# A change to a kernel

A Trainium2 kernel in Tile. Each change is traced through the code before it is run; then its result is given, and at the end why.

## The inputs

From the reference program:

~~~python
D_MODEL = 1024
BATCH = 1
SEQ = 1024
DEPTH = 2
MEM_LEN = 256
CHUNK = 64
NORM_EPS = 1e-6
GLA_HEADS = 4
GLA_DK = 64
GLA_DV = 96
GLA_RANK = 16
GLA_GATE_NORMALIZER = 16.0
GDN_HEADS = 4
GDN_DK = 96
GDN_DV = 96
GDN_CONV = 5
XA_HEADS = 4
XA_DH = 64
GLA_W = GLA_HEADS * GLA_DV
GDN_W = GDN_HEADS * GDN_DV
XA_W = XA_HEADS * XA_DH
MIX_W = GLA_W + GDN_W + XA_W
GDN_QKV_W = 2 * GDN_HEADS * GDN_DK + GDN_W
IN_SIZES = (
    GLA_HEADS * GLA_DK,
    GLA_HEADS * GLA_DK,
    GLA_W,
    GLA_W,
    2 * GLA_RANK,
    GDN_QKV_W,
    GDN_W,
    2 * GDN_HEADS,
    2 * GDN_HEADS,
    XA_W,
    XA_W,
)
IN_W = sum(IN_SIZES)
kernel_name = "hymba_gla_gdn_memxattn_encoder"
_drawn_inputs = setup_inputs
def setup_inputs(seed: int = 0) -> dict:
    key = jax.random.key(seed)
    ks = jax.random.split(key, 20)
    f32 = jnp.float32
    x = jax.random.normal(ks[0], (BATCH, SEQ, D_MODEL), f32)
    mem = jax.random.normal(ks[1], (BATCH, MEM_LEN, D_MODEL), f32)
    norm_w = 1.0 + 0.02 * jax.random.normal(ks[2], (DEPTH, D_MODEL), f32)
    w_in = jax.random.normal(ks[3], (DEPTH, D_MODEL, IN_W), f32) * D_MODEL ** -0.5
    gla_w2 = jax.random.normal(ks[4], (DEPTH, 2, GLA_RANK, GLA_HEADS * GLA_DK), f32) * GLA_RANK ** -0.5
    gla_b = 0.1 * jax.random.normal(ks[5], (DEPTH, 2, GLA_HEADS * GLA_DK), f32)
    gla_norm_w = 1.0 + 0.02 * jax.random.normal(ks[6], (DEPTH, GLA_DV), f32)
    gdn_conv_w = jax.random.normal(ks[7], (DEPTH, GDN_QKV_W, GDN_CONV), f32) * GDN_CONV ** -0.5
    gdn_a_log = jnp.log(jax.random.uniform(ks[8], (DEPTH, 2, GDN_HEADS), f32, 1.0, 16.0))
    dt = jnp.exp(jax.random.uniform(ks[9], (DEPTH, 2, GDN_HEADS), f32,
                                    math.log(1e-3), math.log(1e-1)))
    gdn_dt_bias = dt + jnp.log(-jnp.expm1(-dt))
    gdn_norm_w = 1.0 + 0.02 * jax.random.normal(ks[10], (DEPTH, GDN_DV), f32)
    mem_norm_w = 1.0 + 0.02 * jax.random.normal(ks[11], (DEPTH, D_MODEL), f32)
    xa_w_kv = jax.random.normal(ks[12], (DEPTH, D_MODEL, 2 * XA_W), f32) * D_MODEL ** -0.5
    xa_norm_w = 1.0 + 0.02 * jax.random.normal(ks[13], (DEPTH, XA_DH), f32)
    w_out = jax.random.normal(ks[14], (DEPTH, MIX_W, D_MODEL), f32) * MIX_W ** -0.5
    final_norm_w = 1.0 + 0.02 * jax.random.normal(ks[15], (D_MODEL,), f32)
    return {"x": x, "mem": mem, "norm_w": norm_w, "w_in": w_in, "gla_w2": gla_w2, "gla_b": gla_b,
            "gla_norm_w": gla_norm_w, "gdn_conv_w": gdn_conv_w, "gdn_a_log": gdn_a_log,
            "gdn_dt_bias": gdn_dt_bias, "gdn_norm_w": gdn_norm_w, "mem_norm_w": mem_norm_w,
            "xa_w_kv": xa_w_kv, "xa_norm_w": xa_norm_w, "w_out": w_out, "final_norm_w": final_norm_w}
def setup_inputs(seed=0):
    import zlib
    import numpy as np
    out = dict(_drawn_inputs(seed))
    spreads = {}
    factors = {'gla_b': 2.705,
     'gla_norm_w': 5.671,
     'gdn_norm_w': 6.135,
     'mem_norm_w': 5.153,
     'xa_norm_w': 7.341,
     'final_norm_w': 2.86}
    for name, (base, spread) in spreads.items():
        noise = np.random.default_rng([zlib.crc32(name.encode()), seed]).standard_normal(out[name].shape)
        drawn = base * np.exp(spread * noise) if base else spread * noise
        out[name] = __import__('jax').numpy.asarray(drawn.astype(out[name].dtype))
    for name, factor in factors.items():
        out[name] = (out[name] * factor).astype(out[name].dtype)
    return out
~~~

## The kernel

This version passes the check below. Parts that the changes do not touch are left out, as marked.

~~~python
import math
import numpy as np
import concourse.bass as bass
import concourse.tile as tile
from concourse import mybir
from concourse.masks import make_identity
F32 = mybir.dt.float32
F32R = mybir.dt.float32r
I32 = mybir.dt.int32
BF16 = mybir.dt.bfloat16
AF = mybir.ActivationFunctionType
ALU = mybir.AluOpType
AX = mybir.AxisListType
MT = bass.MemoryType
P = 128
T = 1024
D = 1024
DEPTH = 2
NT = 8
KT = 8
HEADS = 4
HD = 96
GK = 64
MEM = 256
EPS = 1e-6
IN_W = 3376
C_GQ, C_GK, C_GV, C_GZ, C_LR = 0, 256, 512, 896, 1280
C_QKV, C_DZ, C_DB, C_DA, C_XQ, C_XZ = 1312, 2464, 2848, 2856, 2864, 3120
NEG = -30000.0
FILL = 2300
LAG = 2
PRE_D = 24
INV0 = 20000
INV = 6000
CUT = 30
MIX0 = 4
DEN0 = 3
ORD = (4, 3, 5, 2, 6, 1, 7, 0)
class Kern:
    def __init__(self, tc, a, out):
        self.tc = tc
        self.nc = tc.nc
        self.a = a
        self.out = out
        self.flip = 0
    def pool(self, name, bufs=1, side=None, space=None):
        kw = dict(name=name, bufs=bufs)
        if space is not None:
            kw["space"] = space
        if space is not MT.DRAM:
            kw["reuse_waits"] = "tile"
        if side is not None:
            kw["side"] = side
        cm = self.tc.tile_pool(**kw)
        p = cm.__enter__()
        p_close = lambda: cm.__exit__(None, None, None)
        return p, p_close
    def act(self, out, in_, func=AF.Copy, **kw):
        return self.nc.scalar.activation(out, in_, func, **kw)
    def tt(self, out, a, b, op):
        return self.nc.vector.tensor_tensor(out, a, b, op=op)
    def ptt(self, out, a, b, op):
        return self.nc.gpsimd.tensor_tensor(out, a, b, op=op)
    def pin(self, i):
        self.tc.keep_in_program_order(i)
        return i
    def mat(self, *args, **kw):
        return self.pin(self.nc.tensor.matmul(*args, **kw))
    def tpose(self, *args, **kw):
        return self.pin(self.nc.tensor.transpose(*args, **kw))
    def sigmoid(self, out, x):
        self.act(out, x, AF.Exp, scale=-1.0)
        self.act(out, out, AF.Ln, bias=self.epsb(1.0, out))
        self.act(out, out, AF.Exp, scale=-1.0)
    def evac(self, out, in_):
        self.flip ^= 1
        if self.flip:
            self.act(out, in_)
        else:
            self.nc.vector.tensor_copy(out, in_)
    def rstd(self, out, ss, n, eps=EPS, mul=1.0):
        m2 = 1.0 / (mul * mul)
        self.act(out, ss, AF.Ln, scale=m2 / n, bias=self.epsb(m2 * eps, out))
        self.act(out, out, AF.Exp, scale=-0.5)
    def epsb(self, v, like):
        n = like.shape[0]
        return self.consts[round(v, 12)][0:n, :]
    def setup(self):
        nc = self.nc
        nc.scalar.preload_act_table_set("natural_log_exp_and_others")
        self.C, c0 = self.pool("C", side="left")
        C = self.C
        self.ident = C.tile([P, P], F32, name="ident")
# ... lines 94 to 96 left out
        for v in (EPS, EPS * HD, 1.0):
            key = round(v, 12)
            if key not in self.consts:
                t = C.tile([P, 1], F32, name=f"cst{len(self.consts)}")
                nc.vector.memset(t, v)
                self.consts[key] = t
        self.gB = C.tile([P, P], F32, name="gB")
        self.egc = C.tile([P, NT, 8], F32, name="egc")
        self.ekend = C.tile([P, NT, 8], F32, name="ekend")
        self.dec = C.tile([P, 2, NT, 8], F32, name="dec")
        self.nalog = C.tile([P, 8], F32, name="nalog")
        self.dtb = C.tile([P, 8], F32, name="dtb")
        self.convw = C.tile([P, 9, 5], F32, name="convw")
        self.onw = C.tile([P, KT], F32, name="onw")
        self.M = [C.tile([P, 4, NT, 64], F32, name=f"M{d}") for d in range(2)]
        self.DR, c1 = self.pool("DR", space=MT.DRAM)
        self.PS, c2 = self.pool("PS", space=MT.PSUM)
        self.closers = [c2, c1, c0]
    def psum(self, **bufs):
        p, close = self.pool("PX", space=MT.PSUM)
        self.PX, self.bufs = p, bufs
        return close
    def ps(self, tag, shape):
        tag = self.alias.get(tag, tag)
        if tag == "mm":
            return self.mm(shape)
        return self.PX.tile(shape, F32, tag=tag, name=tag, bufs=self.bufs[tag])
    def mm(self, shape=(P, 512)):
        return self.PS.tile(list(shape), F32, tag="mm", name="mm", bufs=2)
    def tr(self, shape=(P, 4, 128)):
        return self.ps("tr", list(shape))
    def split_w(self, pool, src, shape, tag, bufs):
        hi = pool.tile(shape, F32R, tag=tag + "h", name=tag + "h", bufs=bufs)
        raw = pool.tile(shape, F32, tag=tag + "l", name=tag + "r", bufs=bufs + 1)
        lo = pool.tile(shape, F32R, tag=tag + "l", name=tag + "l", bufs=bufs + 1)
        self.nc.sync.dma_start(raw, src)
        self.act(hi, raw)
        self.ptt(lo, raw, hi.bitcast(F32), ALU.subtract)
        return hi, lo
    def mm3(self, out, ah, al, bh, bl, first, last):
        mm = self.mat
        mm(out, ah, bh, start=first, stop=False)
        mm(out, ah, bl, start=False, stop=False)
        mm(out, al, bh, start=False, stop=last)
    def layer(self, l, xin, xout):
        self.sa, self.sb = ("left", "right") if l % 2 == 0 else ("right", "left")
        self.phase_norm(l, xin)
        self.phase_proj(l)
        self.phase_mix(l, xin, xout)
    def norm_rows(self, x, w_bc, out, junk, ss):
        self.act(junk, x, AF.Square, accum_out=ss)
        self.rstd(ss, ss, x.shape[-1])
        self.nc.vector.scalar_tensor_tensor(out, x, ss[:, 0:1], w_bc, op0=ALU.mult, op1=ALU.mult)
    def phase_norm(self, l, xin):
        nc = self.nc
        a = self.a
        self.Hp, self.closeH = self.pool("H", side=self.sa)
        self.W, self.closeW = self.pool("W", side=self.sa)
        N0, closeN0 = self.pool("N0", side=self.sb)
        self.Hh, self.Hl = [[None, None] for _ in range(4)], [[None, None] for _ in range(4)]
        for h in range(2):
            for k in range(4):
                self.Hh[k][h] = self.Hp.tile([P, 2, 512], F32R, name=f"Hh{k}{h}")
                self.Hl[k][h] = self.Hp.tile([P, 2, 512], F32R, name=f"Hl{k}{h}")
        self.lr_d = self.DR.tile([32, T], F32, tag="lrd", name="lr_d")
        closePX = self.psum(tr=2)
        x0 = N0.tile([P, D], F32, name="x0")
        nw = N0.tile([P, D], F32, name="nw")
        junk = N0.tile([P, D], BF16, name="junk")
        xs = {}
        def load(t):
            xs[t] = x0 if t == ORD[0] else N0.tile([P, D], F32, tag="x", name="x", bufs=3)
            nc.sync.dma_start(xs[t], xin[t])
# ... lines 170 to 174 left out
        for k in range(4):
            hi = N0.tile([P, 2, 432], F32R, name=f"w0h{k}")
            raw = N0.tile([P, 2, 432], F32, tag=f"w0l{k + 1}", name=f"w0r{k}", bufs=1)
            ks = slice(2 * k, 2 * k + 2)
            nc.sync.dma_start(raw[:, :, 48:432], win[:, ks, C_GV:C_GV + 384])
            nc.sync.dma_start(raw[:, :, 0:32], win[:, ks, C_LR:C_LR + 32])
            nc.sync.dma_start(raw[:, :, 32:48], win[:, ks, C_DB:C_DB + 16])
            w0h.append(hi)
            w0r.append(raw)
        self.ba = N0.tile([P, NT, 16], F32, name="ba")
        nc.sync.dma_start(self.convw, a["gdn_conv_w"][l].rearrange("(f p) j -> p f j", p=P))
# ... lines 186 to 190 left out
        self.vg = self.DR.tile([NT, P, 384], F32, tag="vg", name="vg")
        lr_tok = N0.tile([P, NT, 32], F32, name="lr_tok")
        def rows(t):
# ... lines 194 to 196 left out
            ss = N0.tile([P, 1], F32, tag="ss", name="ss", bufs=2)
            self.norm_rows(x, nw, x, junk, ss)
            for g in range(2):
# ... lines 200 to 203 left out
                for j in range(2):
# ... lines 205 to 207 left out
                    self.tt(self.Hl[kp][half][:, :, cs], src,
                            self.Hh[kp][half][:, :, cs].bitcast(F32), ALU.subtract)
        def first(t):
            half, tt = t // 4, t % 4
            cs = slice(tt * 128, tt * 128 + 128)
            p0 = self.mm()
            for kp in range(4):
                for j in range(2):
                    self.mm3(p0[:, 0:432], self.Hh[kp][half][:, j, cs], self.Hl[kp][half][:, j, cs],
                             w0h[kp][:, j, :], w0l[kp][:, j, :], kp + j == 0, kp == 3 and j == 1)
            nc.vector.tensor_copy(self.ba[:, t, :], p0[:, 32:48])
            nc.vector.tensor_copy(lr_tok[:, t, :], p0[:, 0:32])
            v_sb = N0.tile([P, 384], F32, tag="v_sb", name="v_sb", bufs=2)
# ... lines 221 to 224 left out
        for k in range(4):
            self.act(w0h[k], w0r[k])
            lo = N0.tile([P, 2, 432], F32R, tag=f"w0l{k}", name=f"w0l{k}", bufs=1)
            self.tt(lo, w0r[k], w0h[k].bitcast(F32), ALU.subtract)
            w0l.append(lo)
        for t in range(NT):
            if t + 2 < NT:
# ... lines 232 to 238 left out
        for g in range(2):
# ... lines 240 to 242 left out
            lr = N0.tile([32, 4, P], F32, tag="lr", name="lr", bufs=2)
# ... lines 244 to 248 left out
    def gates_a(self, N0):
# ... lines 250 to 256 left out
        def sm(name):
            return N0.tile([P, NT, 8], F32, name=name)
        e = sm("g_e")
        self.act(e, b_, AF.Exp, scale=-1.0)
# ... lines 261 to 266 left out
        self.act(y, y, AF.Exp, scale=-1.0)
# ... lines 268 to 282 left out
    def gates_b(self, N0):
        nc = self.nc
        g, beta = self.g, self.beta
        def tri(name, base, cm, pat):
            t = N0.tile([P, P], F32, name=name)
            nc.gpsimd.memset(t, 0.0)
            for h in range(2):
                s = slice(h * 64, h * 64 + 64)
                nc.gpsimd.memset(t[s, s], 1.0)
                nc.gpsimd.affine_select(
                    out=t[s, s], in_=t[s, s], pattern=[[pat, 64]],
                    compare_op=ALU.is_ge, fill=0.0, base=base, channel_multiplier=cm)
            return t
# ... lines 296 to 300 left out
        for h in range(2):
            t = N0.tile([P, P], F32, name=f"half{h}")
# ... lines 303 to 320 left out
        rows = N0.tile([64, 2, P], F32, name="rows")
        self.act(rows[:, 0, :], pt[0:64, 0, :])
        self.act(rows[:, 1, :], pt[0:64, 0, :], AF.Exp)
        self.gcr_d = self.DR.tile([NT, 8, P], F32, tag="gcr", name="gcr_d")
        self.row_d = self.DR.tile([NT, 8, P], F32, tag="rowd", name="row_d")
        nc.sync.dma_start(self.gcr_d.rearrange("t i c -> (t i) c"), rows[:, 0, :])
        nc.sync.dma_start(self.row_d.rearrange("t i c -> (t i) c"), rows[:, 1, :])
    def start_dense(self, l):
        self.qg = self.DR.tile([2, P, T], F32, tag="qg", name="qg")
        self.kg = self.DR.tile([2, P, T], F32, tag="kg", name="kg")
        self.xq = self.DR.tile([2, P, T], F32, tag="xq", name="xq")
        self.zT = self.DR.tile([8, P, T], F32, tag="zT", name="zT")
# ... lines 333 to 342 left out
        self.dense = self.dense_gen(l, items)
        self.tiles = 0
# ... lines 345 to 347 left out
        split = lambda i: self.split_w(self.W, win[:, :, items[i][0]:items[i][0] + 128], [P, KT, 128], "w", 2)
# ... lines 349 to 367 left out
    def pull(self, ns):
        while ns > 0:
            c = next(self.dense, None)
            if c is None:
                return
            ns -= c
    def upto(self, tiles):
        while self.tiles < tiles:
            next(self.dense)
    def spill(self, dst, func=AF.Copy, scale=1.0):
        st = {}
        def sink(half, ps):
            if half == 0:
                st["s"] = self.W.tile([P, T], F32, tag="sp", name="sp", bufs=1)
            s = st["s"]
            sh = s[:, half * 512:half * 512 + 512]
            if func == AF.Silu:
                self.act(sh, ps)
                g = self.W.tile([P, 512], F32, tag="sg", name="sg", bufs=1)
# ... lines 387 to 393 left out
    def conv_sink(self, f):
        nc = self.nc
        st = {}
        def sink(half, ps):
            if half == 0:
                st["pad"] = pad = self.ST.tile([P, T + 4], F32, tag="pad", name="pad", bufs=2)
                st["acc"] = self.ST.tile([P, T], F32, tag="acc", name="acc", bufs=3)
# ... lines 401 to 413 left out
    def conv_t(self, f, dst):
        acc = self.conv_out.pop(f)
        for g in range(2):
            ps = self.tr()
            for j in range(4):
                t = g * 4 + j
                self.tpose(ps[:, j, :], acc[:, t * 128:t * 128 + 128], self.ident)
            self.evac(dst[:, g * 4:g * 4 + 4, :], ps)
    def l2norm(self, ST, tok, mul):
        for g in range(4):
            v = tok[:, g * 2:g * 2 + 2, :].rearrange("p t (h d) -> p (t h) d", h=4)
            sq = ST.tile([P, T], F32, tag="acc", name="sq", bufs=3)[:, 0:8 * HD].rearrange("p (t d) -> p t d", d=HD)
            ss = ST.tile([P, 8], F32, tag="ssq", name="ssq", bufs=2)
            self.act(sq, v, AF.Square)
            self.nc.vector.tensor_reduce(ss, sq, op=ALU.add, axis=AX.X)
            self.rstd(ss, ss, 1.0, mul=mul)
            self.tt(v, v, ss.unsqueeze(2).to_broadcast([P, 8, HD]), ALU.mult)
    def back_t(self, tok, h, dst):
        nc = self.nc
        for g in range(2):
            ps = self.tr()
            for j in range(4):
                self.tpose(ps[0:HD, j, :], tok[:, g * 4 + j, h * HD:h * HD + HD], self.ident)
            self.evac(dst[:, g * 512:g * 512 + 512].rearrange("p (a b) -> p a b", a=4), ps[0:HD])
    def phase_proj(self, l):
# ... lines 439 to 441 left out
        ST = self.ST
        KTp, closeKT = self.pool("KT", side=self.sb)
        closePX = self.psum(tr=2, cp=2, kv=2)
        N = self.decays(GC)
        self.kv_d = self.DR.tile([2, NT, P, 384], F32, tag="kvd", name="kv_d")
        self.qd_d = self.DR.tile([2, HD, 4, T], F32, tag="qdd", name="qd_d")
        kT = [KTp.tile([HD, T], F32, name=f"kT{h}") for h in range(4)]
        qT = KTp.tile([HD, 4, T], F32, name="qT")
        tok = lambda: ST.tile([P, NT, 384], F32, tag="tok", name="tok", bufs=1)
        def v_out(i):
            v = ST.tile([P, NT, P], F32, tag="v_t", name="v_t", bufs=1)
            self.conv_t(6 + i, v)
            nc.sync.dma_start(self.kv_d[1, :, :, i * 128:i * 128 + 128].rearrange("t p c -> p t c"), v)
        U = 1290
# ... lines 456 to 482 left out
        for h in range(4):
            self.back_t(q_tok, h, qT[:, h, :])
            for d in range(2):
                row = ST.tile([P, T], F32, tag="acc", name="row", bufs=3)[0:HD]
                nc.sync.dma_start(row.rearrange("p (t c) -> p t c", t=NT),
                                  self.row_d[:, d * 4 + h].unsqueeze(0).to_broadcast([HD, NT, P]))
                self.ptt(row, row, qT[:, h, :], ALU.mult)
                nc.sync.dma_start(self.qd_d[d, :, h], row)
            self.pull(U)
        for _ in self.phase_a(N, kT, qT, KTp):
            self.pull(U)
        closeKT()
        self.closeST()
        SX, self.closeSX = self.pool("SX", side=self.sb)
        for g in self.invert(l, N, SX):
            self.pull(g)
        closePX()
    def decays(self, GC):
        nc = self.nc
        cap = GC.tile([P, 2, 64], F32, name="cap")
# ... lines 503 to 509 left out
        N = GC.tile([P, 4, NT, 2, 64], F32, name="N")
        gsrc = self.gcr_d.rearrange("t (d h) (f c) -> h f (t d) c", d=2, f=2)
        for h in range(4):
# ... lines 513 to 518 left out
            bshape = [P, NT, 2, 64]
            self.ptt(r, r, gcs.unsqueeze(3).to_broadcast(bshape), ALU.subtract)
            self.tt(r, r, cap.unsqueeze(1).to_broadcast(bshape), ALU.min)
            self.act(r, r, AF.Exp)
            self.ptt(r, r, bts.unsqueeze(3).to_broadcast(bshape), ALU.mult)
        return N
    def phase_a(self, N, kT, qT, SA):
        nc = self.nc
        qkd = self.DR.tile([4, P, NT, 2, 64], F32, tag="qkd", name="qkd")
        self.qkd = qkd
        for h in range(4):
            qk = SA.tile([P, NT, 2, 64], F32, tag="qk", name="qk", bufs=2)
            for g in range(2):
# ... lines 532 to 541 left out
                e = N[:, h, ts]
                self.tt(qk[:, ts], ps[:, :, 1, :].unsqueeze(2).to_broadcast(sh), e, ALU.mult)
                self.tt(e, ps[:, :, 0, :].unsqueeze(2).to_broadcast(sh), e, ALU.mult)
                yield
            nc.sync.dma_start(qkd[h], qk)
    def invert(self, l, N, SX):
        nc = self.nc
        U = SX.tile([P, 2, 32, 32], F32, name="U")
        kv = self.mem_kv(l, SX)
        next(kv)
        Nv = N.rearrange("p h t d (e c) -> p d e (h t) c", e=2)
        turn = lambda v, d: v.rearrange("p s c -> p c s") if d == 0 else v
# ... lines 554 to 557 left out
        X = SX.tile([P, 2, 32, 32], F32, name="X")
# ... lines 559 to 562 left out
        X2 = SX.tile([P, 2, 32, n2], F32, name="X2")
# ... lines 564 to 566 left out
        for j in range(31, 0, -1):
            c0 = max(j - CUT, 0)
            w = n2 - c0
            tmp = SX.tile([P, 2, 32, n2], F32, tag="tmp2", name="tmp2", bufs=1)
            tv = tmp[:, :, 0:j, 0:w]
            sh = [P, 2, j, w]
            self.ptt(tv, U[:, :, 0:j, j:j + 1].to_broadcast(sh), X2[:, :, j:j + 1, c0:].to_broadcast(sh), ALU.mult)
            self.ptt(X2[:, :, 0:j, c0:], X2[:, :, 0:j, c0:], tv, ALU.subtract)
        for j in range(CUT - 1, 0, -1):
            w = CUT - j
            tmp = SX.tile([P, 2, 256], F32, tag="tmp", name="tmp", bufs=1)
            tv = tmp[:, :, 0:j * w].rearrange("p b (s c) -> p b s c", s=j)
            sh = [P, 2, j, w]
            self.tt(tv, U[:, :, 0:j, j:j + 1].to_broadcast(sh), X[:, :, j:j + 1, j:CUT].to_broadcast(sh), ALU.mult)
            self.tt(X[:, :, 0:j, j:CUT], X[:, :, 0:j, j:CUT], tv, ALU.subtract)
        self.act(X[:, :, :, CUT:], X2)
        FT = [SX.tile([P, 4, NT, 32], F32, name=f"FT{d}") for d in range(2)]
        fl = lambda v: v.rearrange("p h t c -> p (h t) c")
        for d in range(2):
            M = self.M[d]
# ... lines 587 to 596 left out
        for g in range(2):
# ... lines 598 to 609 left out
            Y = SX.tile([P, 4, 4, 32], F32, tag="Y", name="Y", bufs=2)
# ... lines 611 to 621 left out
            for d in range(2):
                for f in range(2):
                    rf = f * 64 + d * 32
                    oc = slice((1 - d) * 32, (1 - d) * 32 + 32)
                    self.act(self.M[d][rf:rf + 32, :, g * 4:g * 4 + 4, oc], pz[rf:rf + 32], scale=-1.0)
            yield 1290
    def phase_mix(self, l, xin, xout):
        self.closeSX()
        self.closeGC()
        OA, closeOA = self.pool("OA", side=self.sb)
        MP, closeMP = self.pool("MP", side=self.sb)
        GP, closeGP = self.pool("GP", side=self.sb)
        closePX = self.psum(cp=2, R=1, pt=1, x=2)
        self.alias = {"ga": "x", "gb": "x", "tr": "x", "gx": "x"}
        self.oacc = [OA.tile([P, 384], F32, name=f"oa{t}") for t in range(NT)]
# ... lines 637 to 641 left out
        for _ in self.chain(MP):
            self.block += 1
            for t in range(NT):
                if t not in self.ready_at and self.tails[0] > 2 * t + 1 and self.tails[1] > 2 * (NT - 1 - t) + 1:
                    self.ready_at[t] = self.block + LAG
            ns += FILL
            while ns > 0:
                c = next(fill, 0)
                if not c:
                    ns = 0
                ns -= c
# ... lines 653 to 656 left out
        for _ in fill:
# ... lines 658 to 664 left out
    def filler(self, l, xin, xout, GP, closeGP):
        pre = self.gla_pre(l, GP)
        done = 0
        for i in range(24):
            next(pre, None)
            yield 500
            if i == 1:
                for _ in range(DEN0):
                    next(self.dense, None)
                    yield 1290
            while done < (i + 1) * PRE_D // 24 and next(self.dense, None) is not None:
                done += 1
                yield 1290
        for _ in pre:
            yield 500
        closeGP()
        self.open_mix()
        mixer = self.mixes()
        gated = 0
        for _ in range(MIX0):
            next(self.dense, None)
            yield 1290
        left = (23 - self.tiles) * 8 - 2
        done = 0
        for i in range(24):
            next(mixer)
            yield 700
            while done < (i + 1) * left // 24 and next(self.dense, None) is not None:
                done += 1
                yield 1290
        for c in self.dense:
            yield c
        self.closeW()
        self.closeH()
        self.open_out(l)
        ready = lambda i: (i < NT and self.mixed > i and
                           self.block >= self.ready_at.get(ORD[i], 1 << 30))
        can_mix = lambda: self.mixed < min(gated + 3, NT)
        for i in range(NT + 1):
            g = None
            if i:
                t = ORD[i - 1]
                if i < NT:
                    x = self.OB.tile([P, D], F32, tag="xr", name="xr", bufs=1)
                else:
                    x = self.OX.tile([P, D], F32, tag="big", name="xr", bufs=2)
                self.nc.sync.dma_start(x, xin[t])
                for u, _ in enumerate(self.out_tile(self.OB, t, x, xout)):
                    yield 1290
                    if can_mix():
                        next(mixer, None)
                        yield 700
                    if g is None and ready(i):
                        g = self.gate_tile(self.OG, ORD[i])
                        next(g)
                    elif g and u in (4, 6):
                        next(g)
                        yield 400
            while i < NT and g is None:
                if ready(i):
                    g = self.gate_tile(self.OG, ORD[i])
                    next(g)
                    for _ in range(2):
                        if can_mix():
                            next(mixer, None)
                        yield FILL
                elif can_mix():
                    next(mixer, None)
                    yield 700
                else:
                    yield 0
            if g:
                for _ in g:
                    yield 400
                    if can_mix():
                        next(mixer, None)
                        yield 700
                gated += 1
        for _ in mixer:
            pass
    def open_mix(self):
        self.OX, self.closeOX = self.pool("OX", side=self.sb)
        self.xa_setup(self.OX)
        self.gla_setup(self.OX)
        self.om, self.loaded = {}, {}
        self.mixed = 0
        self.mix_load(ORD[0])
    def open_out(self, l):
        nc = self.nc
        self.OG, self.closeOG = self.pool("OG", side=self.sb)
        self.OB, self.closeOB = self.pool("OB", side=self.sa)
        nc.sync.dma_start(self.onw, self.a["o_norm_w"][l])
        fw = self.OB.tile([P, D], F32, name="fw")
        self.load_wout(l, self.OB)
        self.fw = None
        if l == DEPTH - 1:
            self.fw = fw
            nc.sync.dma_start(fw, self.a["final_norm_w"].to_broadcast([P, D]))
    def mix_load(self, t):
        self.loaded[t] = self.xa_load(self.OX, t), self.gla_load(self.OX, t)
    def mixes(self):
        for i, t in enumerate(ORD):
            o = self.om[t] = self.OX.tile([P, 640], F32, tag="o", name="o", bufs=3)
            xl, gl = self.loaded.pop(t)
            x = self.xa_tile(self.OX, xl, o[:, 384:640])
            g = self.gla_tile(self.OX, gl, o[:, 0:384])
            for j, u in enumerate((x, g, x, g, x, x, g, x)):
                next(u, None)
                if j == 6 and i + 1 < NT:
                    self.mix_load(ORD[i + 1])
                if j == 7:
                    self.mixed = i + 1
                yield
    def prep_load(self, MP, d, t):
        kv = MP.tile([P, 2, 384], F32, tag="kv", name="kv", bufs=2)
        self.nc.sync.dma_start(kv, self.kv_d[:, t].rearrange("k p c -> p k c"))
        return kv
    def prep(self, MP, d, t, kv):
        nc = self.nc
        ds = slice(d * 4, d * 4 + 4)
        M = self.M[d]
        qk = MP.tile([P, 4, 64], F32, tag="qk", name="qkt", bufs=4)
# ... lines 787 to 790 left out
        ke = MP.tile([P, 4, HD], F32, tag="ke", name="ke", bufs=2)
        self.ptt(ke, kt, b4(self.egc[:, t, ds]), ALU.mult)
        kend = MP.tile([P, 4, HD], F32, tag="kend", name="kend", bufs=4)
        self.ptt(kend, kt, b4(self.ekend[:, t, ds]), ALU.mult)
        self.nMb ^= 1
        Mb = self.Mb[self.nMb]
        for f in range(2):
            r = slice(f * 64, f * 64 + 64)
            self.act(Mb[r, :, r], M[r, :, t, :])
        return dict(kend=kend, qk=qk, ke=ke, vt=vt, Mb=Mb)
    def prep_units(self, MP, d, t, p):
        nc = self.nc
        ke, vt, Mb = p["ke"], p["vt"], p["Mb"]
        u = MP.tile([P, 4, HD], F32, tag="u", name="u", bufs=3)
        wq = MP.tile([HD, 4, 2, P], F32, tag="wq", name="wq", bufs=3)
        nc.sync.dma_start(wq.rearrange("p h f c -> p h (f c)")[:, :, 64:192], self.qd_d[d, :, :, t * 128:t * 128 + 128])
        p.update(u=u, wq=wq)
        def units():
            pu = self.ps("pt", [P, 4, HD])
            for h in range(4):
                self.mat(pu[:, h, :], Mb[:, h, :], vt[:, h, :], start=True, stop=True)
            self.evac(u, pu)
            yield
            pw = self.ps("pt", [HD, 4, P])
            for h in range(4):
                self.mat(pw[:, h, :], ke[:, h, :], Mb[:, h, :], start=True, stop=True)
            self.evac(wq.rearrange("p h f (a c) -> p h (f a) c", a=2)[:, :, 0:4:3, :],
                      pw.rearrange("p h (f c) -> p h f c", f=2))
            yield
        return units()
    def chain(self, MP):
        S = [None, None]
        self.nMb = 0
        self.Mb = [MP.tile([P, 4, P], F32, name=f"Mb{i}") for i in range(2)]
# ... lines 825 to 833 left out
        tile_of = lambda d, i: i if d == 0 else NT - 1 - i
        def ahead():
            if order:
                d, i = order.pop(0)
                loads[(d, i)] = self.prep_load(MP, d, tile_of(d, i))
        def scale(d, i):
            if i < NT:
                preps[(d, i)] = self.prep(MP, d, tile_of(d, i), loads.pop((d, i)))
        def load(d, i):
            if i < NT:
                units.append(self.prep_units(MP, d, tile_of(d, i), preps[(d, i)]))
        def unit():
            while units:
                if next(units[0], 1) is None:
                    return
                units.pop(0)
        st = [{}, {}]
        def head(d, n):
# ... lines 852 to 857 left out
            if S[d] is not None:
# ... lines 859 to 861 left out
                vn = MP.tile([P, 4, HD], F32, tag=f"vn{d}", name="vn", bufs=1)
                self.tt(vn[r], pp["u"][r], cp[r], ALU.subtract)
                vnr = vn[r]
                if n < 2 * NT - 1:
                    dS = MP.tile([HD, 4, HD], F32, tag=f"S{d}", name=f"S{d}", bufs=2)
                    dec = self.dec[0:HD, f, t, d * 4:d * 4 + 4]
                    self.ptt(dS, S[d], dec.unsqueeze(2).to_broadcast([HD, 4, HD]), ALU.mult)
                    st[d]["dS"] = dS
            st[d].update(cp=cp, vnr=vnr, first=S[d] is None)
        def tail(d, n):
            pp = preps[(d, n // 2)]
# ... lines 873 to 877 left out
            if n < 2 * NT - 1:
                R = self.ps("R", [P, 4, HD])
                for h in range(4):
                    self.mat(R[0:HD, h, :], pp["kend"][r, h, :], vnr[:, h, :], start=True, stop=True)
                if first:
                    Sn = MP.tile([HD, 4, HD], F32, tag=f"S{d}", name=f"S{d}", bufs=2)
# ... lines 884 to 888 left out
            for h in range(4):
                self.mat(cp[ro, h, :], pp["qk"][r, h, :], vnr[:, h, :],
                         start=first and h == 0, stop=h == 3, skip_group_check=True)
            oa = self.oacc[t][r]
            if (t, f) not in arrived:
                arrived.add((t, f))
                self.act(oa.rearrange("p (h d) -> p h d", h=4), cp[ro])
            else:
                og = MP.tile([P, 4, HD], F32, tag="og", name="og", bufs=1)
# ... lines 898 to 900 left out
        N2 = 2 * NT
        ahead(), ahead()
        scale(0, 0)
        load(0, 0)
        yield
        while units:
            unit()
            yield
        ahead()
        for n in range(N2 + 2):
            if n % 2 == 0:
                scale(1, n // 2), scale(0, n // 2 + 1)
            if n < N2:
                head(0, n)
# ... lines 915 to 924 left out
            if 0 < n <= N2:
                head(1, n - 1)
                while units:
                    unit()
                if n % 2:
                    ahead(), ahead()
                yield
            if n % 2 == 0:
                load(1, n // 2), load(0, n // 2 + 1)
    def gla_pre(self, l, G):
        nc = self.nc
        a = self.a
        one = G.tile([P, 512], F32, name="one")
        nc.gpsimd.memset(one, 1.0)
        nc.gpsimd.memset(one[:, 0:512:128], 0.0)
        lrT = G.tile([32, T], F32, name="lrT")
        nc.sync.dma_start(lrT, self.lr_d)
        w2 = G.tile([32, 2, 256], F32, name="w2")
# ... lines 943 to 945 left out
        gb = G.tile([P, 2, 2], F32, name="gb")
        nc.sync.dma_start(gb, a["gla_b"][l].rearrange("d (q p) -> p d q", p=P))
        self.ge_d = self.DR.tile([4, 2, P, T], F32, tag="ged", name="ge_d")
        self.s_d = self.DR.tile([NT, 4, P, HD], F32, tag="sd", name="s_d")
        groups = [(pr, d, hf) for pr in range(2) for d in range(2) for hf in ((0, 1), (1, 0))[d]]
        st = {}
        def gate(pr, d, hf):
            fresh = hf == d
            if fresh:
                st["pm", pr, d] = G.tile([P, NT], F32, tag="pm", name="pm", bufs=2)
                st["pl", pr, d] = G.tile([P, NT], F32, tag="pl", name="pl", bufs=2)
                st["f", pr, d] = G.tile([P, NT], F32, tag="ff", name="ff", bufs=2)
            pm, pl, f = (st[x, pr, d] for x in ("pm", "pl", "f"))
            cs = slice(hf * 512, hf * 512 + 512)
            qk = G.tile([P, 2, 512], F32, tag="qkin", name="qkin", bufs=1)
# ... lines 961 to 965 left out
            m = G.tile([P, 512], F32, tag="gm", name="gm", bufs=1)
            nc.vector.tensor_scalar(m, ps, bias, 0.0, op0=ALU.add, op1=ALU.min)
            e = G.tile([P, 512], F32, tag="ge", name="ge", bufs=1)
# ... lines 969 to 972 left out
            pc = G.tile([P, 512], F32, tag="gp", name="gp", bufs=1)
# ... lines 974 to 987 left out
            qe = G.tile([P, 2, 512], F32, tag="qe", name="qe", bufs=3)
# ... lines 989 to 996 left out
            else:
                f0, f1 = ((1, 5), (5, 8))[hf]
                self.tt(f[:, f0:f1], pl[:, f0:f1], pm[:, f0 - 1:f1 - 1], ALU.add)
            self.act(f[:, f0:f1], f[:, f0:f1], AF.Exp, scale=1.0 / 16)
            st["qe"] = st.get("qe", []) + [qe]
        def state(pr, d, hf):
            qe = st["qe"].pop(0)
            f = st["f", pr, d]
            U = st.pop("U", None) if hf != d else None
            v = G.tile([P, 4, 2, HD], F32, tag="gv", name="gv", bufs=1)
# ... lines 1007 to 1013 left out
            kt = G.tile([P, 4, P], F32, tag="kt", name="kt", bufs=1)
            self.evac(kt, kp)
            yield
            R = self.ps("gx", [P, 4, HD])
# ... lines 1018 to 1022 left out
            sb = G.tile([P, 4, HD], F32, tag="sb", name="sb", bufs=1)
            for t in order:
                j = t % 4
                if U is not None:
                    tp = t - 1 if d == 0 else t + 1
                    nc.vector.tensor_scalar(sb[:, j, :], U, f[:, tp:tp + 1], None, op0=ALU.mult)
                else:
                    nc.gpsimd.memset(sb[:, j, :], 0.0)
                Un = G.tile([P, HD], F32, tag="U", name="U", bufs=2)
                if U is None:
                    nc.vector.tensor_copy(Un, R[:, j, :])
                else:
                    self.tt(Un, R[:, j, :], sb[:, j, :], ALU.add)
                U = Un
# ... lines 1037 to 1051 left out
    def gla_setup(self, G):
        nc = self.nc
        self.mask = []
        for nm, cm, pat in (("mF", -1, 1), ("mB", 1, -1)):
            m = G.tile([P, P], F32, name=nm)
            nc.gpsimd.memset(m, 1.0)
            nc.gpsimd.affine_select(out=m, in_=m, pattern=[[pat, P]], compare_op=ALU.is_ge, fill=0.0,
                                    base=0, channel_multiplier=cm)
            self.mask.append(m.bitcast(I32))
        self.Ab = [G.tile([P, 4, P], F32, name=f"A{d}") for d in range(2)]
        for d in range(2):
            nc.gpsimd.memset(self.Ab[d], 0.0)
    def gla_load(self, G, t):
        nc = self.nc
        qk = G.tile([P, 4, 2, P], F32, tag="gqk", name="gqk", bufs=1)
        nc.sync.dma_start(qk.rearrange("p h e c -> p (h e) c"),
                          self.ge_d[:, :, :, t * 128:t * 128 + 128].rearrange("h e p c -> p (h e) c"))
        vt = G.tile([P, 4, HD], F32, tag="gv", name="gv", bufs=1)
        nc.sync.dma_start(vt.rearrange("p h d -> p (h d)"), self.vg[t])
        S = G.tile([P, 4, HD], F32, tag="gS", name="gS", bufs=1)
        nc.sync.dma_start(S, self.s_d[t].rearrange("h p c -> p h c"))
        return qk, vt, S
    def gla_tile(self, G, loaded, o):
        qk, vt, S = loaded
# ... lines 1076 to 1082 left out
        A = G.tile([P, 4, P], F32, tag="As", name="As", bufs=1)
# ... lines 1084 to 1090 left out
    def mem_kv(self, l, XP):
        nc = self.nc
        a = self.a
        mT = XP.tile([P, KT, MEM], F32, name="mT")
        mw = XP.tile([P, D], F32, name="mw")
        return self.mem_units(l, XP, mT, mw)
    def mem_units(self, l, XP, mT, mw):
        nc = self.nc
# ... lines 1099 to 1102 left out
        for m in range(2):
            x = XP.tile([P, D], F32, tag="mx", name="mx", bufs=2)
            nc.sync.dma_start(x, a["mem"][0, m * 128:m * 128 + 128, :])
            junk = XP.tile([P, D], BF16, tag="junk", name="mj", bufs=1)
            ss = XP.tile([P, 1], F32, tag="ss", name="mss", bufs=2)
            self.act(junk, x, AF.Square, accum_out=ss)
            self.rstd(ss, ss, D)
            self.act(x, x, scale=ss[:, 0:1])
            self.ptt(x, x, mw, ALU.mult)
            xs.append(x)
        yield 0
# ... lines 1114 to 1121 left out
        self.mkv = self.DR.tile([P, 4, MEM], F32, tag="mkv", name="mkv")
        kv = XP.tile([P, 4, MEM], F32, tag="mx", name="kv", bufs=2)
        for e in range(2):
            ps = [self.ps("kv", [P, MEM]) for _ in range(2)]
            for c in range(2):
                w = XP.tile([P, 4, 256], F32, tag="wkv", name="wkv", bufs=2)
                nc.sync.dma_start(w, wkv[:, 4 * c:4 * c + 4, e * 256:e * 256 + 256])
                for j in range(4):
                    k = 4 * c + j
                    for i in range(2):
                        if e == 0:
                            x, y = w[:, j, i * 128:i * 128 + 128], mT[:, k, :]
                        else:
                            x, y = mT[:, k, i * 128:i * 128 + 128], w[:, j, :]
                        self.mat(ps[i], x, y, start=k == 0, stop=k == KT - 1)
                yield 1290
            for i in range(2):
                self.act(kv[:, e * 2 + i, :], ps[i])
        nc.sync.dma_start(self.mkv, kv)
    def xa_setup(self, XP):
        mkv = XP.tile([P, 4, MEM], F32, name="mkv")
        self.nc.sync.dma_start(mkv, self.mkv)
        self.mkT, self.mv = mkv[:, 0:2, :], mkv[:, 2:4, :]
    def xa_load(self, XP, t):
        xq = XP.tile([P, 2, P], F32, tag="xq", name="xq", bufs=1)
        self.nc.sync.dma_start(xq, self.xq[:, :, t * 128:t * 128 + 128].rearrange("q p c -> p q c"))
        return xq
    def xa_tile(self, XP, xq, o):
        nc = self.nc
        mkT, mv = self.mkT, self.mv
        sc = 64 ** -0.5
        pe = XP.tile([P, 4, MEM], F32, tag="big", name="pe", bufs=2)
        sm = XP.tile([P, 4], F32, tag="xsm", name="xsm", bufs=2)
        mx = XP.tile([P, 4], F32, tag="xmx", name="xmx", bufs=2)
        for hh in range(2):
# ... lines 1157 to 1161 left out
            nc.vector.tensor_reduce(mx[:, hs], psc, op=ALU.max, axis=AX.X)
            nc.vector.tensor_scalar(mx[:, hs], mx[:, hs], -sc, None, op0=ALU.mult)
            for pr in range(2):
                i = hh * 2 + pr
                self.act(pe[:, i, :], psc[:, pr, :], AF.Exp, scale=sc, bias=mx[:, i:i + 1],
                         accum_out=sm[:, i:i + 1])
            yield
        nc.vector.reciprocal(sm, sm)
        pT = XP.tile([P, 4, 2, P], F32, tag="big", name="pT", bufs=2)
# ... lines 1171 to 1183 left out
        self.tt(o.rearrange("p (q h d) -> p h q d", q=2, h=2),
                po.rearrange("p (h q) d -> p h q d", h=2),
                sm.rearrange("p (h q) -> p h q", h=2).unsqueeze(3).to_broadcast([P, 2, 2, 64]), ALU.mult)
        yield
    def load_wout(self, l, pool):
        nc = self.nc
        wo = self.a["w_out"][l].rearrange("(k p) c -> p k c", p=P)
        self.wo = [[None] * KT for _ in range(2)]
        LAG_W = 6
        raws = []
        def raw(i):
            if i + LAG_W < 2 * KT:
                return pool.tile([P, 512], F32, tag=f"wol{i + LAG_W}", name=f"wor{i}", bufs=1)
            j = i + LAG_W - 2 * KT
            if j % 2 == 0:
                tag, n, where = (("xr", 1, pool), ("oh", 2, self.OG), ("ol", 2, self.OG))[j // 2]
                raws.append(where.tile([P, D], F32, tag=tag, name=f"wor{i}", bufs=n))
            return raws[-1][:, j % 2 * 512:j % 2 * 512 + 512]
        for c in range(2):
            for k in range(KT):
                i = c * KT + k
                hi = pool.tile([P, 512], F32R, name=f"woh{c}{k}")
                r = raw(i)
                lo = pool.tile([P, 512], F32R, tag=f"wol{i}", name=f"wol{i}", bufs=1)
                nc.sync.dma_start(r, wo[:, k, c * 512:c * 512 + 512])
                self.act(hi, r, scale=self.onw[:, k:k + 1])
                nc.vector.scalar_tensor_tensor(lo, r, self.onw[:, k:k + 1], hi.bitcast(F32),
                                               op0=ALU.mult, op1=ALU.subtract)
                self.wo[c][k] = (hi, lo)
    def gate_tile(self, OX, t):
        nc = self.nc
        om, oa = self.om.pop(t), self.oacc[t]
        z = OX.tile([P, KT, P], F32, tag="z", name="z", bufs=1)
        nc.sync.dma_start(z, self.zT[:, :, t * 128:t * 128 + 128].rearrange("k p c -> p k c"))
        sq = self.OX.tile([P, D], F32, tag="big", name="osq", bufs=2)
        ss = OX.tile([P, 12], F32, tag="oss", name="oss", bufs=2)
        self.act(sq[:, 0:640], om, AF.Square)
        self.act(sq[:, 640:1024], oa, AF.Square)
        h4 = lambda v: v.rearrange("p (h d) -> p h d", h=4)
        groups = ((om[:, 0:384], sq[:, 0:384], ss[:, 0:4]), (oa, sq[:, 640:1024], ss[:, 8:12]),
                  (om[:, 384:640], sq[:, 384:640], ss[:, 4:8]))
        for _, q, s in groups:
            nc.vector.tensor_reduce(s, h4(q), op=ALU.add, axis=AX.X)
        nc.vector.tensor_scalar(ss[:, 4:8], ss[:, 4:8], HD / 64.0, None, op0=ALU.mult)
        self.rstd(ss, ss, HD)
        for v, _, s in groups:
            self.tt(h4(v), h4(v), s.unsqueeze(2).to_broadcast([P, 4, v.shape[1] // 4]), ALU.mult)
        cols = [v[:, c:c + 128] for v, _, _ in groups for c in range(0, v.shape[1], 128)]
        yield
        oh = OX.tile([P, KT, P], F32R, tag="oh", name="oh", bufs=2)
        ol = OX.tile([P, KT, P], F32R, tag="ol", name="ol", bufs=2)
        self.oT = getattr(self, "oT", {})
        self.oT[t] = (oh, ol)
        for g in range(2):
            gs = slice(g * 4, g * 4 + 4)
            ps = self.tr()
            for j in range(4):
                k = g * 4 + j
                self.tpose(ps[:, j, :], cols[k], self.ident)
            self.tt(z[:, gs, :], ps, z[:, gs, :], ALU.mult)
            self.act(oh[:, gs, :], z[:, gs, :])
            self.ptt(ol[:, gs, :], z[:, gs, :], oh[:, gs, :].bitcast(F32), ALU.subtract)
            yield
    def out_tile(self, OX, t, x, xout):
        nc = self.nc
        oh, ol = self.oT.pop(t)
        for c in range(2):
            cs = slice(c * 512, c * 512 + 512)
            ps = self.mm()
            for k in range(KT):
                wh, wl = self.wo[c][k]
                self.mm3(ps, oh[:, k, :], ol[:, k, :], wh, wl, k == 0, k == KT - 1)
                if k % 2 and k < KT - 1:
                    yield
            self.tt(x[:, cs], ps, x[:, cs], ALU.add)
            yield
        if self.fw is not None:
            junk = self.OX.tile([P, D], F32, tag="big", name="ojunk", bufs=2)
            fs = OX.tile([P, 1], F32, tag="ofs", name="ofs", bufs=2)
            self.norm_rows(x, self.fw, x, junk, fs)
        (nc.gpsimd if t == ORD[-1] else nc.scalar).dma_start(xout[t], x)
def build(tc, a, out):
# ... lines 1266 to 1269 left out
    for l in range(DEPTH):
        if l == DEPTH - 1:
            dst = xo
        else:
            dst = k.DR.tile([NT, P, D], F32, name=f"xres{l}")
# ... lines 1275 to 1278 left out
_INS = ["x", "mem", "norm_w", "w_in", "gla_w2", "gla_b", "gdn_conv_w", "gdn_a_log", "gdn_dt_bias",
        "mem_norm_w", "xa_w_kv", "w_out", "final_norm_w"]
def kernel(**inputs):
# ... lines 1282 to 1287 left out
    onw = _np.concatenate([_np.tile(inputs["gla_norm_w"], (1, 4)), _np.tile(inputs["gdn_norm_w"], (1, 4)),
                           _np.tile(inputs["xa_norm_w"], (1, 4))], axis=1)
    ins["o_norm_w"] = _np.ascontiguousarray(onw.reshape(DEPTH, KT, P).transpose(0, 2, 1))
    ins["final_norm_w"] = ins["final_norm_w"].reshape(1, D)
    nc = _bacc.Bacc("TRN2", target_bir_lowering=False, num_devices=1)
    arrays, aps = {}, {}
    for name, arr in ins.items():
        arrays[f"in_{name}_dram"] = arr
        aps[name] = nc.dram_tensor(f"in_{name}_dram", arr.shape, _mybir.dt.from_np(arr.dtype),
                                   kind="ExternalInput").ap()
    out = nc.dram_tensor("out_0_dram", (1, T, D), _mybir.dt.float32, kind="ExternalOutput").ap()
    with _tile.TileContext(nc, schedule_with_timeline_sim=True) as tc:
        build(tc, aps, out)
    r = _run(nc, [arrays], core_ids=[0])
    return r.results[0]["out_0_dram"]
~~~

## The check

Each version is built for the chip and then run in the instruction-level simulator with its race detector on. The run must end, and the outputs must be finite and agree with the reference within bounds. A version can fail by a data race, a semaphore race, a deadlock, NaN or inf, wrong values, a read of memory that it has not written, or a refusal by the build. The simulator fills memory that was never written with NaN and refuses most reads of bytes that still belong to an earlier tile. Tile gives a tile its slot at its first write; tiles of one tag take their slots in the order in which the code first writes them, while other ready work may be reordered; a deadlock over slots is found when the kernel is built.

## Change 1, to the kernel above

~~~diff
--- before.py
+++ after.py
@@ -27,13 +27,16 @@
 C_GQ, C_GK, C_GV, C_GZ, C_LR = 0, 256, 512, 896, 1280
 C_QKV, C_DZ, C_DB, C_DA, C_XQ, C_XZ = 1312, 2464, 2848, 2856, 2864, 3120
 NEG = -30000.0
-FILL = 2300
+FILL = 1500
 LAG = 2
 PRE_D = 24
 INV0 = 20000
 INV = 6000
 CUT = 30
-MIX0 = 4
+MIX0 = 5
+MIXN = 20
+GAP0 = 0
+WPM = 2
 DEN0 = 3
 ORD = (4, 3, 5, 2, 6, 1, 7, 0)
 class Kern:
@@ -686,17 +689,24 @@
             yield 1290
         left = (23 - self.tiles) * 8 - 2
         done = 0
-        for i in range(24):
+        for i in range(MIXN):
             next(mixer)
             yield 700
-            while done < (i + 1) * left // 24 and next(self.dense, None) is not None:
+            while done < (i + 1) * left // MIXN and next(self.dense, None) is not None:
                 done += 1
                 yield 1290
         for c in self.dense:
             yield c
         self.closeW()
         self.closeH()
-        self.open_out(l)
+        wout = self.open_out(l)
+        for _ in range(24 - MIXN):
+            for _ in range(WPM):
+                next(wout, None)
+            next(mixer)
+            yield 700
+        while self.wo[0][KT - 1] is None:
+            next(wout)
         ready = lambda i: (i < NT and self.mixed > i and
                            self.block >= self.ready_at.get(ORD[i], 1 << 30))
         can_mix = lambda: self.mixed < min(gated + 3, NT)
@@ -709,7 +719,11 @@
                 else:
                     x = self.OX.tile([P, D], F32, tag="big", name="xr", bufs=2)
                 self.nc.sync.dma_start(x, xin[t])
+                for _ in range(2):
+                    next(wout, None)
                 for u, _ in enumerate(self.out_tile(self.OB, t, x, xout)):
+                    for _ in range(2):
+                        next(wout, None)
                     yield 1290
                     if can_mix():
                         next(mixer, None)
@@ -740,6 +754,10 @@
                         next(mixer, None)
                         yield 700
                 gated += 1
+                if i == 0:
+                    for _ in range(GAP0):
+                        next(mixer, None)
+                        yield 700
         for _ in mixer:
             pass
     def open_mix(self):
@@ -755,11 +773,11 @@
         self.OB, self.closeOB = self.pool("OB", side=self.sa)
         nc.sync.dma_start(self.onw, self.a["o_norm_w"][l])
         fw = self.OB.tile([P, D], F32, name="fw")
-        self.load_wout(l, self.OB)
         self.fw = None
         if l == DEPTH - 1:
             self.fw = fw
             nc.sync.dma_start(fw, self.a["final_norm_w"].to_broadcast([P, D]))
+        return self.load_wout(l, self.OB)
     def mix_load(self, t):
         self.loaded[t] = self.xa_load(self.OX, t), self.gla_load(self.OX, t)
     def mixes(self):
@@ -1199,17 +1217,30 @@
                 tag, n, where = (("xr", 1, pool), ("oh", 2, self.OG), ("ol", 2, self.OG))[j // 2]
                 raws.append(where.tile([P, D], F32, tag=tag, name=f"wor{i}", bufs=n))
             return raws[-1][:, j % 2 * 512:j % 2 * 512 + 512]
-        for c in range(2):
-            for k in range(KT):
-                i = c * KT + k
-                hi = pool.tile([P, 512], F32R, name=f"woh{c}{k}")
-                r = raw(i)
-                lo = pool.tile([P, 512], F32R, tag=f"wol{i}", name=f"wol{i}", bufs=1)
-                nc.sync.dma_start(r, wo[:, k, c * 512:c * 512 + 512])
-                self.act(hi, r, scale=self.onw[:, k:k + 1])
-                nc.vector.scalar_tensor_tensor(lo, r, self.onw[:, k:k + 1], hi.bitcast(F32),
-                                               op0=ALU.mult, op1=ALU.subtract)
-                self.wo[c][k] = (hi, lo)
+        tiles = [raw(i) for i in range(2 * KT)]
+        def fetch(i):
+            c, k = divmod(i, KT)
+            nc.sync.dma_start(tiles[i], wo[:, k, c * 512:c * 512 + 512])
+        def split(i):
+            c, k = divmod(i, KT)
+            r = tiles[i]
+            hi = pool.tile([P, 512], F32R, name=f"woh{c}{k}")
+            lo = pool.tile([P, 512], F32R, tag=f"wol{i}", name=f"wol{i}", bufs=1)
+            self.act(hi, r, scale=self.onw[:, k:k + 1])
+            nc.vector.scalar_tensor_tensor(lo, r, self.onw[:, k:k + 1], hi.bitcast(F32),
+                                           op0=ALU.mult, op1=ALU.subtract)
+            self.wo[c][k] = (hi, lo)
+        ahead = 2
+        for i in range(KT + ahead):
+            fetch(i)
+            if i >= ahead:
+                split(i - ahead)
+            yield
+        for i in range(KT + ahead, 2 * KT):
+            fetch(i)
+        for i in range(KT, 2 * KT):
+            split(i)
+            yield
     def gate_tile(self, OX, t):
         nc = self.nc
         om, oa = self.om.pop(t), self.oacc[t]
~~~

### Trace

1. Hunks in order.
 - Constants: `FILL` 2300 to 1500 and `MIX0` 4 to 5. `MIXN = 20`, `GAP0 = 0` and `WPM = 2` are new.
 - `filler`, mixer loop: 24 trips become `MIXN`. The dense quota is divided by `MIXN`.
 - `filler`, after `closeH`: `wout = self.open_out(l)`, then four trips of two `next(wout, None)` and one `next(mixer)`, then a `while` on `self.wo[0][KT - 1]`.
 - `filler`, output loop: two `next(wout, None)` after the load of `x` and two more after each yield of `out_tile`. Touches tag `xr` in OB, tags `oh` and `ol` in OG, and `wol*`.
 - `filler`, gap loop of `GAP0` trips, which is zero.
 - `open_out`: returns the generator. The call moves below the `fw` load.
 - `load_wout`: a generator. All raw tiles are made first, then `fetch` and `split` are interleaved with yields.

2. Constants and mixer. `FILL` alters only how much filler is drawn per block of the chain. `mixes` yields 8 units for each of 8 tiles. Before: 24 units ahead of `open_out`. Now: 20 before it and 24 − 20 = 4 after it, so again 24, which is three tiles. Tag `o` has `bufs=3`, so three live outputs fit. OX stays open after `closeH`, and OG is opened on top of it on the same side, so the four late units still write an open pool. `MIX0 = 5` draws one more `next(self.dense, None)`; `left` is computed from `self.tiles` afterwards, and `for c in self.dense` drains whatever remains. The body of `dense_gen` is left out. Nothing printed breaks here.

3. New names. Is `self.wo` set before `while self.wo[0][KT - 1] is None` reads it? The generator body, including `self.wo = [[None] * KT for _ in range(2)]`, runs at the first `next`. Four trips of `WPM` 2 come before the `while`, so it is set, in layer 1 too, where the first `next` replaces the old table. `self.onw` is loaded by the DMA in `open_out`, ahead of every `split`. `self.OG` and `self.OB` are assigned before the generator starts.

4. Counting the generator. `ahead = 2`, `KT = 8`, so the first loop has i = 0..9.
 - next 1: `fetch(0)`. next 2: `fetch(1)`. next 3: `fetch(2)`, `split(0)`.
 - next 8: `fetch(7)`, `split(5)`. This ends the four mixer trips.
 - The `while` draws next 9 (`split(6)`) and next 10 (`fetch(9)`, `split(7)`). Then `self.wo[0][7]` is set and the loop stops.
 The generator is now suspended at the yield of i = 9. `fetch(10)` to `fetch(15)` have not been issued. next 11 would issue all six and `split(8)`; next 12 `split(9)`; next 13 `split(10)`; next 18 `split(15)`.

5. Tags `wol*`. Raw i for i < 10 has tag `wol{i+6}`, `bufs=1`, and `lo` i has tag `wol{i}`. For `wol6`: raw 0 is written at next 1 and read by `split(0)` at next 3; `lo` 6 is written at next 9. For `wol15`: raw 9 is written at next 10, read by `split(9)` at next 12, and `lo` 15 comes at next 18. Every raw is written and last read before its successor's first write, so these tags close. Making the tile objects early does not matter, since a slot is given at the first write.

6. Raws 10 to 15. For i = 10, j = 0: tag `xr`, `bufs` 1, pool OB; i = 11 uses the second half of the same tile. i = 12 and 13 share one of tag `oh` in OG; i = 14 and 15 share one of tag `ol`. Before the change all of these were written and read inside `open_out`, so `xr` was free before any `x` was loaded. What is the order now?

7. Output loop by hand. Trip i = 0 has no `out_tile`; it runs `gate_tile(self.OG, ORD[0])` to the end, writing one `oh` and one `ol`. The gap loop has zero trips, and no `next(wout)` occurs in this trip. Trip i = 1, t = `ORD[0]` = 4: `i < NT`, so
 `x = self.OB.tile([P, D], F32, tag="xr", name="xr", bufs=1)`, then `self.nc.sync.dma_start(x, xin[t])`. This is the first write ever made to tag `xr` in this OB. Only after it comes `for _ in range(2): next(wout, None)`, which is next 11 and 12. Next 11 issues `fetch(10)`, that is `nc.sync.dma_start(tiles[10], ...)`, the first write of the raw tile of tag `xr`.

8. Does the raw tile get its slot while `x` is live? The tag has one slot, held by `x`, so the raw tile waits for the release of `x`. `x` is last used in `out_tile`: `self.tt(x[:, cs], ps, x[:, cs], ALU.add)` for c = 0 and c = 1, then `dma_start(xout[t], x)` (with `norm_rows` between in the last layer). The c = 1 sum reads `ps`, filled by `self.mm3(ps, oh[:, k, :], ol[:, k, :], wh, wl, ...)` with `wh, wl = self.wo[1][k]`. For k = 2 that pair is `split(10)`: `self.act(hi, r, ...)` with `r = tiles[10]`. So:
 - `fetch(10)` waits for the release of `x`;
 - `split(10)` waits for `fetch(10)`;
 - the matmul of c = 1, k = 2 waits for `split(10)`;
 - the second sum into `x`, and so its release, waits for that matmul.
 This is a cycle.

9. Can reordering break it? Tiles of one tag are first written in the order of the code, so the raw tile cannot be written ahead of `x`, even though its `tile()` call came earlier. Could the Python reach c = 1 with `wo[1][2]` still None and fail otherwise? Two nexts before `out_tile` and two after each of the four yields of c = 0 make next 11 to 20; the generator ends after 18, so all pairs are set. The trace completes and the cycle is left to the scheduler.

10. The other two tags. `oh`, `bufs` 2: the gated tile of `ORD[0]` has one slot and raw 12 takes the other. Raw 12 is read by `split(12)` and `split(13)`, which need no later `oh`, so it would be released before the gate of `ORD[1]` writes. `ol` is the same with raw 14. These two make no cycle of their own. The pools and tile sizes of the output phase are unchanged, so no space question arises.

11. Weighing. One fault was found: the single `xr` slot of OB goes to `x` of the first output tile before raw weights 10 and 11, while the end of that tile needs those weights. It holds on every schedule and already in layer 0. A cycle over slots is found when the kernel is built, before any simulation. The other moved pieces close. The forecast is a deadlock at the build.

Verdict before the run: it deadlocks (chance of passing: 4 in 100).

### Result

The version deadlocked.

~~~text
DeadlockException: Deadlock detected!
Tile wor10_4865 (needed by I-5059, InstDMACopy from kernel.py::1223) is waiting for a slot of tag 'xr' of pool 'OB' (bufs=1); all of that tag's slots are held by xr_5057.
Tile gqk_5362 (needed by I-5363, InstDMACopy from kernel.py::1085) is waiting for a slot of tag 'gqk' (without tag= or offset=, a tile's tag is its name) of pool 'OX' (bufs=1); all of that tag's slots are held by gqk_4937.
Tile gv_5364 (needed by I-5365, InstDMACopy from kernel.py::1088) is waiting for a slot of tag 'gv' (without tag= or offset=, a tile's tag is its name) of pool 'OX' (bufs=1); all of that tag's slots are held by gv_4939.
Tile gS_5366 (needed by I-5367, InstDMACopy from kernel.py::1090) is waiting for a slot of tag 'gS' (without tag= or offset=, a tile's tag is its name) of pool 'OX' (bufs=1); all of that tag's slots are held by gS_4941.
Tile z_5465 (needed by I-5466, InstDMACopy from kernel.py::1248) is waiting for a slot of tag 'z' (without tag= or offset=, a tile's tag is its name) of pool 'OG' (bufs=1); all of that tag's slots are held by z_5129.
Tile xq_5604 (needed by I-5605, InstDMACopy from kernel.py::1165) is waiting for a slot of tag 'xq' (without tag= or offset=, a tile's tag is its name) of pool 'OX' (bufs=1); all of that tag's slots are held by xq_5360.
If the tiles on a line above must be live at the same time, raise bufs= for their tag or give some of them another tag.
  line 1330, in kernel: with _tile.TileContext(nc, schedule_with_timeline_sim=True) as tc:
~~~

## Trying a fix

Steps 7 and 8 found it: `wor10_4865` is raw 10, whose `fetch(10)` (I-5059) waits for the only `xr` slot of OB, held by `xr_5057`, the first `x`. The repair must place raw 10's writes and reads ahead of that `x`; a second buffer would cost space.

~~~diff
--- before.py
+++ after.py
@@ -715,4 +715,6 @@
             if i:
                 t = ORD[i - 1]
+                for _ in range(4):
+                    next(wout, None)
                 if i < NT:
                     x = self.OB.tile([P, D], F32, tag="xr", name="xr", bufs=1)
@@ -720,6 +722,4 @@
                     x = self.OX.tile([P, D], F32, tag="big", name="xr", bufs=2)
                 self.nc.sync.dma_start(x, xin[t])
-                for _ in range(2):
-                    next(wout, None)
                 for u, _ in enumerate(self.out_tile(self.OB, t, x, xout)):
                     for _ in range(2):
~~~

Nexts 11 to 14 now precede `x`: they fetch raws 10 to 15 and issue splits 8 to 11, so raw 10 and 11 are read before the tag moves on. Splits 12 to 15 follow at u = 0 and u = 1, before the second gate writes `oh` and `ol` at u = 4. No tile or space is added. The four late mixer units remain the main risk, since the deadlock may have hidden a fault there. Chance of passing: 88 in 100.

The patched version passed the check.

The pass confirms that the cycle is gone and that the four late mixer units, the forecast's main risk, hid no second fault that the check finds; the patched version was not run on a chip. The patch cures the fault for the check. It gives up issuing the first output tile's load of `x` ahead of the last weight fetches. Letting the `while` draw on through `split(11)` would be another place; it was not run. The forecast's "must" is too strict: the message also offers more buffers or another tag, which were not run either. In the forecast, "at u = 4" holds only at the earliest, since the second gate starts when `ready(i)` allows.

## Why change 1 failed

The deciding rule comes from the check: tiles of one tag are first written in code order. With one slot, the tile written first must therefore be releasable without the one behind it. Before the change `load_wout` ran whole inside `open_out`, so the raw weights of tag `xr` were written and read ahead of every `x` of that tag.

The waits that the message lists for OX and for `z` are likely consequences: they are gone once the `xr` order is mended.

On a chip. The build stops while the instructions are being ordered, so no program exists and nothing reaches a chip.

On a chip. The build stops while the instructions are being ordered, so no program exists and nothing reaches a chip.

The trace in hindsight. The forecast was right, by the real cause. Steps 4, 7 and 8 decided it, and they hold when recounted.

The result settles the doubt of step 9: the Python trace completed and the scheduler found the cycle. Step 10's view that `oh` and `ol` make no cycle fits the message, which lists neither, and the pass of the patched version, which keeps raws 12 to 15 in those tags. Step 11's "already in layer 0" is not settled by the message, which names no layer. Step 2 left `dense_gen` unseen, which did not matter.

To carry over. When a change delays some first writes of a tag, as drawing a load in pieces does, find which tile now takes the last free slot first, and check whether its release needs the tile that waits behind it.
